# A change to a kernel

A Trainium2 kernel in raw Bass. Each change is traced through the code before it is run; then its result is given, and at the end why.

## The inputs

From the reference program:

~~~python
D_MODEL = 1024
BATCH = 1
SEQ = 1024
DEPTH = 1
N_META = 16
EPS = 1e-6
MLA_HEADS = 8
Q_LORA_RANK = 384
KV_LORA_RANK = 256
QK_NOPE_DIM = 128
QK_ROPE_DIM = 64
V_HEAD_DIM = 128
MLA_WIDTH = MLA_HEADS * V_HEAD_DIM
ROPE_THETA = 10000.0
Q_BLOCK = 128
HGRN_KEY_DIM = 128
HGRN_HEADS = D_MODEL // HGRN_KEY_DIM
HGRN_VAL_DIM = D_MODEL // HGRN_HEADS
HGRN_K_WIDTH = HGRN_HEADS * HGRN_KEY_DIM
HGRN_V_WIDTH = HGRN_HEADS * HGRN_VAL_DIM
CHUNK = 64
SUB_CHUNK = 16
N_SUB = CHUNK // SUB_CHUNK
HGRN_PAD = CHUNK - N_META
D_FF = -(-8 * D_MODEL // (3 * 256)) * 256
IN_SIZES = [Q_LORA_RANK, KV_LORA_RANK, QK_ROPE_DIM,
            HGRN_K_WIDTH, HGRN_K_WIDTH, HGRN_K_WIDTH, HGRN_V_WIDTH, HGRN_V_WIDTH,
            D_MODEL, D_MODEL]
IN_WIDTH = int(sum(IN_SIZES))
IN_SPLIT = [int(v) for v in np.cumsum(IN_SIZES)[:-1]]
kernel_name = "hybrid_mla_hgrn2_gated_encoder"
_drawn_inputs = setup_inputs
def setup_inputs(seed: int = 0) -> dict:
    key = jax.random.key(seed)
    ks = jax.random.split(key, 20)
    f32 = jnp.float32
    nrm = lambda k, shape, fan_in: jax.random.normal(k, shape, f32) * fan_in ** -0.5
    gain = lambda k, shape: 1.0 + 0.02 * jax.random.normal(k, shape, f32)
    return {
        "x": jax.random.normal(ks[0], (BATCH, SEQ, D_MODEL), f32),
        "meta_tokens": jax.random.normal(ks[1], (N_META, D_MODEL), f32),
        "g_mix_pre": gain(ks[2], (DEPTH, D_MODEL)),
        "w_in": nrm(ks[3], (DEPTH, D_MODEL, IN_WIDTH), D_MODEL),
        "g_cq": gain(ks[4], (DEPTH, Q_LORA_RANK)),
        "g_ckv": gain(ks[5], (DEPTH, KV_LORA_RANK)),
        "w_uq": nrm(ks[6], (DEPTH, Q_LORA_RANK, MLA_HEADS * (QK_NOPE_DIM + QK_ROPE_DIM)), Q_LORA_RANK),
        "w_ukv": nrm(ks[7], (DEPTH, KV_LORA_RANK, MLA_HEADS * (QK_NOPE_DIM + V_HEAD_DIM)), KV_LORA_RANK),
        "lb_logits": 0.1 * jax.random.normal(ks[8], (DEPTH + 1, 2, HGRN_K_WIDTH), f32),
        "g_hgrn": gain(ks[9], (DEPTH, HGRN_VAL_DIM)),
        "w_o": nrm(ks[10], (DEPTH, D_MODEL, D_MODEL), D_MODEL),
        "g_mix_post": gain(ks[11], (DEPTH, D_MODEL)),
        "g_ffn_pre": gain(ks[12], (DEPTH, D_MODEL)),
        "w_gate": nrm(ks[13], (DEPTH, D_MODEL, D_FF), D_MODEL),
        "w_up": nrm(ks[14], (DEPTH, D_MODEL, D_FF), D_MODEL),
        "w_down": nrm(ks[15], (DEPTH, D_FF, D_MODEL), D_FF),
        "g_ffn_post": gain(ks[16], (DEPTH, D_MODEL)),
    }
def setup_inputs(seed=0):
    import zlib
    import numpy as np
    out = dict(_drawn_inputs(seed))
    spreads = {}
    factors = {'meta_tokens': 2.798,
     'g_cq': 8.0,
     'g_ckv': 8.0,
     'lb_logits': 22.475,
     'g_hgrn': 25.128,
     'g_mix_post': 3.428,
     'g_ffn_pre': 3.474,
     'g_ffn_post': 17.473}
    for name, (base, spread) in spreads.items():
        noise = np.random.default_rng([zlib.crc32(name.encode()), seed]).standard_normal(out[name].shape)
        drawn = base * np.exp(spread * noise) if base else spread * noise
        out[name] = __import__('jax').numpy.asarray(drawn.astype(out[name].dtype))
    for name, factor in factors.items():
        out[name] = (out[name] * factor).astype(out[name].dtype)
    return out
~~~

## The kernel

This version passes the check below. Parts that the changes do not touch are left out, as marked.

~~~python
from contextlib import ExitStack
import numpy as np
import concourse.bass as bass
from concourse import mybir
F32 = mybir.dt.float32
F32R = mybir.dt.float32r
U32 = mybir.dt.uint32
ACT = mybir.ActivationFunctionType
ALU = mybir.AluOpType
AX = mybir.AxisListType
P = 128
D = 1024
SEQ = 1024
META = 16
L = SEQ + META
EPS = 1e-6
KT = D // P
HEADS = 8
# ... lines 19 to 22 left out
FT = D_FF // P
# ... lines 24 to 27 left out
HALF = 512
# ... lines 29 to 33 left out
class At:
    def __init__(self, base, j=None, step=1):
        self.base, self.j, self.step = base, j, step
    def count(self, per, k, lag=0):
        n = (self.base - lag) * per + k
        return n if self.j is None else self.j * (per * self.step) + n
    def index(self):
        return self.base if self.j is None else self.j * self.step + self.base
class Signal:
    def __init__(self, sem, per):
        self.sem, self.per = sem, per
    def wait(self, eng, at, k, lag=0):
        n = at.count(self.per, k, lag)
        if at.j is None and n <= 0:
            return
        assert at.j is not None or n > 0
        eng.wait_ge(self.sem, n)
# ... lines 51 to 56 left out
        self.raw, self.hi, self.lo = (sb(f"w_{n}", [P, 2 * KT * P], dt)
                                      for n, dt in (("raw", F32), ("hi", F32R), ("lo", F32R)))
        self.sem_in = [Signal(t.sem(f"w_in{i}"), 3 * 16) for i in range(2)]
        self.hi_done, self.lo_done = Signal(t.sem("w_hi_done"), 6), Signal(t.sem("w_lo_done"), 6)
# ... lines 61 to 70 left out
def normalize_and_values(nc, t, hn_hi, hn_lo, weights):
    with ExitStack() as c:
        def sb(name, shape, dt=F32):
            return c.enter_context(nc.sbuf_tensor(name, shape, dt))
        X = sb("X", [P, KT, L])
        square = [t.raw[:, i * L:(i + 1) * L] for i in range(2)]
        square_sum, rs = t.raw[:, 2 * L:3 * L], t.raw[:, 3 * L:4 * L]
# ... lines 78 to 85 left out
        bank = [c.enter_context(nc.psum_tensor(f"n_bank{i}", [P, HALF], F32)) for i in range(BANKS)]
        sem = t.sem
        consts_in, lb_in = sem("consts_in"), sem("lb_in")
        x_in = [sem(f"x_in{k}") for k in range(KT)]
# ... lines 90 to 205 left out
                def weight_lo(part):
                    i = part % 2
                    pool.wait_ge(vw_hi_done, part + 1)
                    pool.tensor_tensor(vw_lo[i], vw_raw[i], vw_hi[i].bitcast(F32), ALU.subtract
                                       ).then_inc(vw_lo_done, 1)
# ... lines 211 to 251 left out
FWD, BWD = 0, 1
# ... lines 253 to 256 left out
        self.after = [sum(len(x) for x in chunks[:s + 1]) for s in range(6)]
# ... lines 258 to 287 left out
def hgrn_heads(nc, t, hn_hi, hn_lo, weights):
    with ExitStack() as c:
        def sb(name, shape, dt=F32):
            return c.enter_context(nc.sbuf_tensor(name, shape, dt))
        w_raw, w_hi, w_lo, w_in, w_hi_done, w_lo_done = weights.of_blocks()
# ... lines 293 to 297 left out
        q, gate = sb("q", [P, SEQ]), sb("gate", [P, SEQ])
# ... lines 299 to 307 left out
        square = sb("o_square", [P, HALF])
        rs = square
        r = sb("r", [P, HALF])
        waited = sb("waited", [P, 1])
        bank = [c.enter_context(nc.psum_tensor(f"h_bank{i}", [P, HALF], F32)) for i in range(8)]
        ends_bank, in_bank, o_bank, u_bank = bank[4:8]
        def signal(name, per):
            return Signal(t.sem(name), per)
# ... lines 316 to 318 left out
        key_done, q_done, gate_done, sums_done = (signal("key_done", 2), signal("q_done", 1),
                                                  signal("gate_done", 2), signal("sums_done", 2))
# ... lines 321 to 325 left out
        o_done, o_squared, o_summed = signal("o_done", 2), signal("o_squared", 2), signal("o_summed", 2)
# ... lines 327 to 342 left out
        def place(dd, name, g=0):
# ... lines 344 to 437 left out
                def weight_hi(p, s):
                    w_in[s % 2].wait(act, p, 16 * (s // 2 + 1))
                    proj_done.wait(act, p, projections(p).after[s - 2] if s >= 2 else 0)
                    act.copy(w_hi[s % 2][:], w_raw[s % 2][:]).then_inc(w_hi_done.sem, 1)
# ... lines 442 to 604 left out
                def weight_lo(p, s):
                    w_hi_done.wait(dve, p, s + 1)
                    dve.tensor_tensor(w_lo[s % 2][:], w_raw[s % 2][:], w_hi[s % 2][:].bitcast(F32),
                                      ALU.subtract).then_inc(w_lo_done.sem, 1)
# ... lines 609 to 722 left out
def dram_head(x, i):
    return x[bass.ds(i, 1)].rearrange("a p n -> (a p) n")
# ... lines 725 to 727 left out
class Latents:
    def __init__(self, t, weights, memory, semaphores):
        def sb(name, shape, dt=F32):
# ... lines 731 to 736 stand in the diff
        self.table = sb("rope_table", [P, L])
        self.weights = (*(x[0] for x in weights.blocks()),
                        signal("aw_in", 16), signal("aw_hi_done", 1), signal("aw_lo_done", 1))
def latents(nc, t, lat):
    with ExitStack() as c:
        def sb(name, shape, dt=F32):
            return c.enter_context(nc.sbuf_tensor(name, shape, dt))
        w_raw = [sb(f"lw_raw{i}", [P, KVT, HALF]) for i in range(2)]
        w_hi = [sb(f"lw_hi{i}", [P, KVT, HALF], F32R) for i in range(2)]
        w_lo = [sb(f"lw_lo{i}", [P, KVT, HALF], F32R) for i in range(2)]
        aw_raw, aw_hi, aw_lo, aw_in, aw_hi_done, aw_lo_done = lat.weights
        TILES = [("ckv", 0), ("ckv", 1), ("cq", 0), ("cq", 1), ("cq", 2)]
# ... lines 749 to 751 left out
        square = {x: sb(f"l_square_{x[0]}{x[1]}", [P, width[x[0]]]) for x in TILES}
        rs = {n: sb(f"rs_{n}", [P, width[n]]) for n in ("ckv", "cq")}
        hi, lo = ({n: lat.parts[n, x] for n in ("ckv", "cq")} for x in ("hi", "lo"))
        turned = sb("kr_turned", [P, L])
        stage = [sb(f"mv_stage{i}", [P, HALF]) for i in range(2)]
        bank = [c.enter_context(nc.psum_tensor(f"l_bank{i}", [P, HALF], F32)) for i in range(8)]
        sum_banks = {"cq": bank[3:5], "ckv": bank[5:8]}
        sem = t.sem
        w_in, table_in = [sem(f"lw_in{i}") for i in range(2)], sem("table_in")
        w_hi_done, w_lo_done = sem("lw_hi_done"), sem("lw_lo_done")
# ... lines 762 to 770 left out
        with nc.Block() as block:
# ... lines 772 to 798 left out
                def weight_hi(b):
                    act.wait_ge(w_in[b], 16)
                    act.copy(w_hi[b][:], w_raw[b][:]).then_inc(w_hi_done, 1)
# ... lines 802 to 862 left out
            def _(pe):
# ... lines 864 to 877 left out
                for u, (half, tile) in enumerate(units):
# ... lines 879 to 883 left out
                    for k in range(KVT):
                        last = three(pe, bank[5 + u % 3][:], hi["ckv"][:, k, cols], lo["ckv"][:, k, cols],
                                     w_hi[half][:, k, :], w_lo[half][:, k, :], k == 0, k == KVT - 1)
                    last.then_inc(v_done, 1)
def attention_heads(nc, t, weights, lat, used):
# ... lines 889 to 894 stand in the diff
        table = lat.table
        w_raw, w_hi, w_lo, w_in, w_hi_done, w_lo_done = lat.weights
        q_nope = {(x, i): sb(f"q_nope_{x}{i}", [P, HALF], F32R) for x in both_parts for i in range(2)}
# ... lines 898 to 901 left out
        TILES, QS = TT + 1, HALF // P
# ... lines 903 to 910 left out
        sums, sums_tail, inv = ([sb(f"{n}{i}", [P, QS]) for i in range(2)] for n in ("sums", "sums_tail", "inv"))
        minus_scale = sb("minus_scale", [P, 1])
        RING = 3
# ... lines 914 to 920 stand in the diff
        first, second = s_bank[0][:, 0:HALF], s_bank[0][:, HALF:2 * HALF]
        PIECES = [("k", 2 * QT, KVT, ckv, a, w, out) for (a, w), out in zip(CHUNKS3, (first, second, tail_bank[:]))]
# ... lines 923 to 925 left out
        NP_ = len(PIECES)
        OF_SEGMENT = (range(5), range(5, 7))
        BY_ACT = [i for i, piece in enumerate(PIECES) if not piece[0].startswith("rope")]
        def signal(name, per):
            return Signal(t.sem(name), per)
        cleared = t.sem("attention_cleared")
        v_in, v_hi_done, v_lo_done = signal("av_in", 32), signal("av_hi_done", 1), signal("av_lo_done", 1)
        piece_done, piece_hi, piece_read = (signal("a_piece", NP_), signal("a_piece_hi", len(BY_ACT)),
                                            signal("a_read", NP_))
# ... lines 935 to 937 left out
        exp_done, sum_done, inv_done, p_done = (signal(n, 2 * QS) for n in ("exp_done", "sum_done", "inv_done",
                                                                            "p_done"))
# ... lines 940 to 946 stand in the diff
            with eng.Fori(0, HEADS // 2 - 1) as j:
                both(At(2, j, 2), At(1, j, 2))
# ... lines 949 to 954 left out
        with nc.Block() as block:
            @block.sync
            def _(sp):
                for s in used:
                    sp.sem_clear(s)
                def both(p, h):
# ... lines 961 to 969 left out
                    if h is not None:
                        hh = h.index()
                        for i in range(2):
# ... lines 973 to 975 left out
                            sp.dma_start(rec[i][:], dram_head(t.d_r, hh)[:, cols]).then_inc(gate_in[i].sem, 16)
                    if p is not None:
                        w_hi_done.wait(sp, p, 1)
# ... lines 979 to 991 stand in the diff
# ... lines 992 to 1004 left out
                    pool.tensor_tensor(v["lo", par][:], v_raw, v["hi", par][:].bitcast(F32), ALU.subtract
                                       ).then_inc(v_lo_done.sem, 1)
                def both(p, h):
                    for which, (cur, nxt) in enumerate(segments(p, h)):
                        if p is not None:
                            if which == 0:
                                values(p)
                            else:
                                weights(p, 2)
                        if cur is not None:
# ... lines 1015 to 1021 stand in the diff
            def _(act):
                def weights(at, k):
# ... lines 1024 to 1032 left out
                        act.copy(k_nope["hi", par][:, a:a + w], src[:, 0:w]).then_inc(piece_hi.sem, 1)
# ... lines 1034 to 1037 left out
                    act.copy(q_nope["hi", half][:], src).then_inc(piece_hi.sem, 1)
                def fold_high(p, half):
                    fold_done.wait(act, p, half + 1)
                    act.copy(q_rope["hi", half][:], o_bank[:]).then_inc(fold_hi.sem, 1)
# ... lines 1042 to 1045 left out
                    act.copy(v["hi", par][:], v_raw).then_inc(v_hi_done.sem, 1)
# ... lines 1047 to 1056 left out
                def high(cur, k):
                    h, i = cur
                    e = i * TILES + k
                    turn_done.wait(act, h, e + 1)
# ... lines 1061 to 1067 stand in the diff
                                piece(p, i)
# ... lines 1069 to 1073 left out
                    for j in range(QS):
# ... lines 1075 to 1080 left out
                        if j == 1 and p is not None:
                            if which == 0:
# ... lines 1083 to 1088 stand in the diff
                iterations(act, both)
            @block.vector
            def _(dve):
# ... lines 1092 to 1097 left out
                        dve.tensor_tensor(k_nope["lo", par][:, a:a + w], src[:, 0:w],
                                          k_nope["hi", par][:, a:a + w].bitcast(F32),
                                          ALU.subtract).then_inc(piece_read.sem, 1)
# ... lines 1101 to 1103 left out
                        dve.tensor_tensor(q_nope["lo", half][:], src, q_nope["hi", half][:].bitcast(F32),
                                          ALU.subtract).then_inc(piece_read.sem, 1)
# ... lines 1106 to 1112 left out
                    dve.tensor_tensor(q_rope["lo", half][0:ROPE, :], o_bank[0:ROPE, :],
                                      q_rope["hi", half][0:ROPE, :].bitcast(F32), ALU.subtract
                                      ).then_inc(fold_lo.sem, 1)
# ... lines 1116 to 1144 left out
                def low(cur, k):
                    h, i = cur
                    p_hi.wait(dve, h, i * TILES + k + 1)
# ... lines 1148 to 1154 stand in the diff
                    if cur is not None:
# ... lines 1156 to 1159 left out
                    for j in range(QS):
# ... lines 1161 to 1164 left out
                        if nxt is not None:
                            find_shift(nxt, j)
# ... lines 1167 to 1178 stand in the diff
                        segment(cur, nxt, p, which)
                iterations(dve, both)
            @block.tensor
            def _(pe):
# ... lines 1183 to 1250 left out
                def multiply(cur, k, p=None):
                    h, i = cur
                    par = h.base % 2
                    if k == 0:
                        v_lo_done.wait(pe, h, 1)
                        gated.wait(pe, h, i)
                        if p is not None:
                            fold_lo.wait(pe, p, i + 1)
                    p_lo.wait(pe, h, i * TILES + k + 1)
                    three(pe, o_bank[:], v["hi", par][:, k, :], v["lo", par][:, k, :],
                          turned_hi[k % RING][:], turned_lo[k % RING][:], k == 0,
                          k == TILES - 1).then_inc(pv_done.sem, 1)
                def segment(cur, nxt, p, which):
# ... lines 1264 to 1283 left out
                    if cur is not None:
                        multiply(cur, TILES - 1)
                def both(p, h):
# ... lines 1287 to 1293 stand in the diff
        def shared(*tensors):
            with ExitStack() as place:
# ... lines 1296 to 1321 stand in the diff
        y_sum, h_sum = silu, sq_sum
        out_sum_bank, h_sum_bank = bank[2], bank[3]
        sem = t.sem
        w_in = [sem(f"fw_in{i}") for i in range(2)]
# ... lines 1326 to 1332 stand in the diff
        o_scaled, h_done, h_squared, h_added, h_summed, h_rs = (
            sem(n) for n in ("out_scaled", "h_done", "h_squared", "h_added", "h_summed", "h_rs"))
        n_done, n_hi, n_lo, h_out, h_zeroed = sem("n_done"), sem("n_hi"), sem("n_lo"), sem("h_out"), sem("h_zeroed")
        def signal(name, per):
            return Signal(sem(name), per)
        gate_done, up_done, sig_done, silu_done, prod_done, hid_hi, hid_lo = (
            signal(n, 1) for n in ("ffn_gate_done", "ffn_up_done", "ffn_sig_done", "ffn_silu_done",
                                   "ffn_prod_done", "hidden_hi_done", "hidden_lo_done"))
# ... lines 1341 to 1343 left out
        f_scaled, out_added, stored = sem("f_scaled"), sem("result_added"), sem("result_stored")
# ... lines 1345 to 1382 left out
        with nc.Block() as block:
            @block.sync
            def _(sp):
# ... lines 1386 to 1406 left out
                def load_out(b):
                    if b > 2:
                        sp.wait_ge(w_hi_done, b - 2)
                        sp.wait_ge(w_lo_done, b - 2)
                    sp.dma_start(w_raw[b % 2][:], t.d["w_out"][b % KT]).then_inc(w_in[b % 2], 16)
# ... lines 1412 to 1426 stand in the diff
                    load_out(b)
# ... lines 1428 to 1453 left out
            def _(pool):
                def add_square(e):
                    m = e % KT
                    if m == 0:
                        return
                    pool.wait_ge(o_squared, e + 1)
                    if m == 1 and e > KT:
                        pool.wait_ge(o_summed, 1)
                    if m > 1:
# ... lines 1463 to 1476 stand in the diff
            def _(act):
                def weight_hi(per, at, s, k):
                    act.wait_ge(w_in[k % 2], landed(per, at, s, k))
                    act.copy(w_hi[k % 2][:], w_raw[k % 2][:]).then_inc(w_hi_done, 1)
                def feed(s):
                    def tile(at, beside):
                        up_done.wait(act, at, 1, lag=1)
                        weight_hi(2, at, s, 1)
                        gate_done.wait(act, at, 1)
                        prod_done.wait(act, at, 1, lag=1)
                        act.activation(silu[:], gate_bank[:], ACT.Sigmoid).then_inc(sig_done.sem, 1)
                        weight_hi(2, at, s, 2)
                        beside()
                        prod_done.wait(act, at, 1)
                        act.copy(hidden["hi"][:, bass.ds(at.index() - s * FT, 1), :],
                                 prod[:].unsqueeze(1)).then_inc(hid_hi.sem, 1)
                    return tile
# ... lines 1494 to 1520 left out
                def weight_hi_out(b):
                    act.wait_ge(w_in[b % 2], 16 * ((b + 1) // 2))
                    if b >= 2:
                        act.wait_ge(o_done, b - 1)
                    act.copy(w_hi[b % 2][:], w_raw[b % 2][:]).then_inc(w_hi_done, 1)
# ... lines 1526 to 1532 left out
                def o_inverse_rms(s):
# ... lines 1534 to 1545 stand in the diff
                    act.copy(h[s][:, m, :], bank[b % 2][:]).then_inc(o_copied, 1)
                    if b >= 2:
                        before = b - 2
                        act.wait_ge(o_added, before // KT * (KT - 1) + max(before % KT, 1))
                    act.activation(square[b % 2][:], bank[b % 2][:], ACT.Square).then_inc(o_squared, 1)
                def square_h(m):
                    act.wait_ge(h_done, m + 1)
                    act.activation(h_square[0][m], h[0][:, m, :], ACT.Square).then_inc(h_squared, 1)
                def normed_hi(m):
                    act.wait_ge(n_done, m + 1)
                    act.copy(acts[0]["hi"][:, m, :], normed[m % 2]).then_inc(n_hi, 1)
                def square_h_step(i, pair):
                    act.wait_ge(h_done, pair.count(2, KT + i + 1))
                    act.wait_ge(h_added, pair.count(2, KT + i - 1))
                    src = h[1][:, bass.ds(pair.index() * 2 + i, 1), :]
                    act.activation(h_square[1][i].unsqueeze(1), src, ACT.Square).then_inc(h_squared, 1)
                def normed_hi_step(i, pair):
                    act.wait_ge(n_done, pair.count(2, KT + i + 1))
# ... lines 1564 to 1596 stand in the diff
                act.wait_ge(out_added, KT)
# ... lines 1598 to 1601 left out
            def _(dve):
# ... lines 1603 to 1614 left out
                        dve.tensor_tensor(hidden["lo"][:, f, :], prod[:].unsqueeze(1),
                                          hidden["hi"][:, f, :].bitcast(F32), ALU.subtract
                                          ).then_inc(hid_lo.sem, 1)
# ... lines 1618 to 1623 left out
                def finish(i, pair):
# ... lines 1625 to 1628 left out
                    dve.scalar_tensor_tensor(out=y[:, m, :], in0=y[:, m, :], scalar=gain, in1=rs[:].unsqueeze(1),
                                             op0=ALU.mult, op1=ALU.mult).then_inc(f_scaled, 1)
                    dve.wait_ge(f_scaled, pair.count(2, i + 1))
# ... lines 1632 to 1642 stand in the diff
                                             ).then_inc(o_scaled, 1)
                    dve.wait_ge(o_scaled, e)
                    dve.tensor_tensor(h[s][:, m, :], h[s][:, m, :], x_res[:, m, :], ALU.add).then_inc(h_done, 1)
                def add_square(src):
                    dve.tensor_tensor(h_sum[:], h_sum[:], src, ALU.add).then_inc(h_added, 1)
# ... lines 1648 to 1651 left out
                    dve.tensor_tensor(acts[s]["lo"][:, m, :], normed[i].unsqueeze(1),
                                      acts[s]["hi"][:, m, :].bitcast(F32), ALU.subtract).then_inc(n_lo, 1)
# ... lines 1654 to 1676 left out
                def clear_h_sum(s):
                    if s:
                        dve.wait_ge(h_summed, s)
                    dve.memset(h_sum[:], 0.0).then_inc(h_zeroed, 1)
                    dve.wait_ge(h_zeroed, s + 1)
                def weight_lo_out(b):
# ... lines 1683 to 1695 stand in the diff
                    residual(0, slice(m, m + 1), t.gain("mix_post", m), m + 1)
# ... lines 1697 to 1707 left out
                for m in range(KT + 1):
                    if m < KT:
                        if m >= 2:
                            dve.wait_ge(n_lo, m - 1)
                        normalize(0, m % 2, slice(m, m + 1), t.gain("ffn_pre", m))
# ... lines 1713 to 1724 stand in the diff
                pairs(dve, 0, pair)
# ... lines 1726 to 1728 left out
                tiles(dve, 1, feed(1), ("one", nothing), ("one", clear_sum), ("over", finish))
# ... lines 1730 to 1732 left out
                for m in range(KT + 1):
                    if m < KT:
                        dve.scalar_tensor_tensor(out=y[:, m, :], in0=y[:, m, :], scalar=t.gain("ffn_post", m),
                                                 in1=rs[:], op0=ALU.mult, op1=ALU.mult).then_inc(f_scaled, 1)
                    if m and m - 1 not in BY_POOL:
# ... lines 1738 to 1746 stand in the diff
                def feed(s):
# ... lines 1748 to 1754 stand in the diff
                        beside()
                    return tile
# ... lines 1757 to 1776 left out
                def project(b, between=(None, None)):
                    s = b // KT
                    if b:
                        pe.wait_ge(w_lo_done, b)
# ... lines 1781 to 1788 stand in the diff
                            between[1]()
                    last.then_inc(o_done, 1)
                def add_up_o(s):
                    pe.wait_ge(o_added, (KT - 1) * (s + 1))
                    if s:
                        pe.wait_ge(o_rs, 2)
                    pe.matmul(out_sum_bank[:], t.const("ones"), y_sum[:], start=True, stop=True).then_inc(o_summed, 1)
                def add_up_h(s):
                    pe.wait_ge(h_added, KT * (s + 1))
                    if s:
                        pe.wait_ge(h_rs, 2)
                    pe.matmul(h_sum_bank[:], t.const("ones"), h_sum[:], start=True, stop=True).then_inc(h_summed, 1)
# ... lines 1801 to 1810 stand in the diff
                pairs(pe, 1, down(1))
# ... lines 1812 to 1815 left out
    def sem(self, name):
        handle = self.sems.enter_context(self.nc.semaphore(name))
        self.taken.append(handle)
        return handle
# ... lines 1820 to 1822 left out
    def const(self, name):
        i = [n for n, _ in CONSTS].index(name)
        return self.consts[:, i * P:(i + 1) * P]
# ... lines 1826 to 1844 left out
def bass_hybrid_encoder_layer(nc, d, out):
    with ExitStack() as ctx:
        early = ExitStack()
        t = Shared(nc, early)
# ... lines 1849 to 1855 stand in the diff
        t.d_r = nc.dram_tensor("hgrn_out", (HEADS, P, SEQ), F32, kind="Internal").ap()
        t.consts = ctx.enter_context(nc.sbuf_tensor("consts", [P, N_CONSTS], F32))
# ... lines 1858 to 1861 left out
        weights = Weights(t, lambda name, shape, dt: ctx.enter_context(nc.sbuf_tensor(name, shape, dt)))
        with nc.sbuf_tensor("raw", [P, 6 * L], F32) as raw:
            t.raw = raw
            with nc.sbuf_tensor("hn_hi", [P, KT, L], F32R) as hn_hi, nc.sbuf_tensor("hn_lo", [P, KT, L], F32R) as hn_lo:
                normalize_and_values(nc, t, hn_hi, hn_lo, weights)
                hgrn_heads(nc, t, hn_hi, hn_lo, weights)
            with ExitStack() as of_attention:
# ... lines 1869 to 1877 stand in the diff
# ... lines 1878 to 1884 left out
    at = np.cumsum([0, Q_RANK, KV_RANK, ROPE] + [D] * 7)
# ... lines 1886 to 1902 left out
    tiles = lambda m, n, k: np.stack([moving_last(np.asarray(m)[:, i * P:(i + 1) * P], k, P) for i in range(n)])
# ... lines 1904 to 1913 left out
        np.full((P, 1), EPS, np.float32)], axis=1)
# ... lines 1915 to 1927 left out
~~~

## The check

Each version is built for the chip and then run in the instruction-level simulator with its race detector on. The run must end, and the outputs must be finite and agree with the reference within bounds. A version can fail by a data race, a semaphore race, a deadlock, NaN or inf, wrong values, a read of memory that it has not written, or a refusal by the build. The simulator fills memory that was never written with NaN and refuses most reads of bytes that still belong to an earlier tile. The race detector takes semaphore waits and drains, with what follows from them, as order. Queue order serves between TensorE's matmuls and transposes, except in the row-tile case below; on another engine it does not order a compute instruction's write after an earlier compute instruction's read, whatever the distance. It also counts as data races, when nothing orders them, two engines on one PSUM bank and 32-partition quadrant, reads included; two matmuls from different row tiles of one tiling mode into one bank and quadrant; and two Pool instructions in which different Q7 cores both read or both write the same 16 partitions, the cores being counted from each operand's start partition. A wait on an engine's compute instruction covers its earlier compute instructions. Most reads of SBUF or PSUM bytes last written under another tensor's name are refused, padding included.

## Change 1, to the kernel above

~~~diff
--- before.py
+++ after.py
@@ -731,6 +731,10 @@
             return memory.enter_context(t.nc.sbuf_tensor(name, shape, dt))
         def signal(name, per):
             return Signal(semaphores.enter_context(t.nc.semaphore(name)), per)
+        self.mixed_first = sb("mixed_first", [P, KT, HALF])
+        with ExitStack() as place:
+            self.mixed_parts = {x: place.enter_context(t.nc.sbuf_tensor(f"mixed_first_{x}", [P, KT, HALF], F32R))
+                                for x in ("hi", "lo")}
         self.parts = {(n, x): sb(f"{n}_{x}", [P, k, w], F32R)
                       for n, k, w in (("cq", QT, SEQ), ("ckv", KVT, LK)) for x in ("hi", "lo")}
         self.kr = sb("kr_pair", [P, L], F32R)
@@ -889,6 +893,7 @@
     with ExitStack() as c:
         def sb(name, shape, dt=F32):
             return c.enter_context(nc.sbuf_tensor(name, shape, dt))
+        mixed_second = sb("mixed_second", [P, HALF])
         both_parts = ("hi", "lo")
         cq, ckv = ({x: lat.parts[n, x] for x in both_parts} for n in ("cq", "ckv"))
         kr = lat.kr
@@ -914,7 +919,8 @@
         turned_hi = [sb(f"prob_hi{i}", [P, HALF], F32R) for i in range(RING)]
         turned_lo = [sb(f"prob_lo{i}", [P, HALF], F32R) for i in range(RING)]
         rec = [sb(f"rec{i}", [P, HALF]) for i in range(2)]
-        mixed = [sb(f"mixed{i}", [P, HALF]) for i in range(2)]
+        def mixed(h, i):
+            return mixed_second[:].unsqueeze(1) if i else lat.mixed_first[:, bass.ds(h.index(), 1), :]
         s_bank = [c.enter_context(nc.psum_tensor(f"a_scores{i}", [P, 2 * HALF], F32)) for i in range(2)]
         bank = [c.enter_context(nc.psum_tensor(f"a_bank{i}", [P, HALF], F32)) for i in range(4)]
         tail_bank, turn_bank, o_bank = bank[0], bank[1:3], bank[3]
@@ -940,7 +946,8 @@
         turn_done, p_hi, p_lo, pv_done = (signal(n, 2 * TILES) for n in ("turn_done", "p_hi", "p_lo", "pv_done"))
         gated, mix_done = signal("gated", 2), signal("mix_done", 2)
         gate_in = [signal(f"gate_in{i}", 32) for i in range(2)]
-        mixed_out = [signal(f"mixed_out{i}", 16) for i in range(2)]
+        mixed_out = signal("mixed_out", 16)
+        first_hi, first_lo = t.sem("mixed_first_hi"), t.sem("mixed_first_lo")
         def iterations(eng, both):
             both(At(0), None)
             both(At(1), At(0))
@@ -979,13 +986,9 @@
                         w_lo_done.wait(sp, p, 1)
                         sp.dma_start(w_raw[:], dram_block(t.d["w_head"], p.index() + 1)).then_inc(w_in.sem, 16)
                     if h is not None:
-                        for i in range(2):
-                            mix_done.wait(sp, h, i + 1)
-                            sp.dma_start(dram_head(t.d_mixed, hh)[:, i * HALF:(i + 1) * HALF],
-                                         mixed[i][:]).then_inc(mixed_out[i].sem, 16)
+                        mix_done.wait(sp, h, 2)
+                        sp.dma_start(dram_head(t.d_mixed, hh), mixed_second[:]).then_inc(mixed_out.sem, 16)
                 iterations(sp, both)
-                for i in range(2):
-                    sp.wait_ge(mixed_out[i].sem, 16 * HEADS)
             @block.gpsimd
             def _(pool):
                 pool.memset(minus_scale[:], -SM_SCALE).then_inc(cleared, 1)
@@ -1015,7 +1018,7 @@
                             x, i = cur
                             gated.wait(pool, x, i + 1)
                             gate_in[i].wait(pool, x, 32)
-                            pool.tensor_tensor(mixed[i][:], mixed[i][:], rec[i][:], ALU.add
+                            pool.tensor_tensor(mixed(x, i), mixed(x, i), rec[i][:].unsqueeze(1), ALU.add
                                                ).then_inc(mix_done.sem, 1)
                 iterations(pool, both)
             @block.scalar
@@ -1061,7 +1064,13 @@
                     pv_done.wait(act, h, e + 1 - RING)
                     act.copy(turned_hi[k % RING][:], turn_bank[k % 2][:]).then_inc(p_hi.sem, 1)
                 act.preload_act_table_set("natural_log_exp_and_others")
+                def split_high(k):
+                    if k == 0:
+                        piece_done.wait(act, At(HEADS - 1), NP_)
+                    mix_done.wait(act, At(k), 1)
+                    act.copy(lat.mixed_parts["hi"][:, k, :], lat.mixed_first[:, k, :]).then_inc(first_hi, 1)
                 def segment(cur, nxt, p, which):
+                    last = p is None
                     if p is not None:
                         for i in OF_SEGMENT[which]:
                             if i in BY_ACT:
@@ -1083,6 +1092,8 @@
                                 values(p)
                             else:
                                 weights(p, 2)
+                        if last:
+                            split_high(which * QS + j)
                 def both(p, h):
                     for which, (cur, nxt) in enumerate(segments(p, h)):
                         segment(cur, nxt, p, which)
@@ -1148,7 +1159,12 @@
                     dve.tensor_tensor(turned_lo[k % RING][:], turn_bank[k % 2][:],
                                       turned_hi[k % RING][:].bitcast(F32), ALU.subtract
                                       ).then_inc(p_lo.sem, 1)
+                def split_low(k):
+                    dve.wait_ge(first_hi, k + 1)
+                    dve.tensor_tensor(lat.mixed_parts["lo"][:, k, :], lat.mixed_first[:, k, :],
+                                      lat.mixed_parts["hi"][:, k, :].bitcast(F32), ALU.subtract).then_inc(first_lo, 1)
                 def segment(cur, nxt, p, which):
+                    last = p is None
                     if p is not None:
                         for i in OF_SEGMENT[which]:
                             piece(p, i)
@@ -1167,12 +1183,16 @@
                             normalize(nxt, j)
                         if cur is not None and 2 * j + 3 < TILES:
                             low(cur, 2 * j + 3)
+                        if last:
+                            split_low(which * QS + j)
                     if cur is not None:
                         h, i = cur
                         pv_done.wait(dve, h, (i + 1) * TILES)
                         gate_in[i].wait(dve, h, 32)
-                        mixed_out[i].wait(dve, h, 16, lag=1)
-                        dve.tensor_tensor(mixed[i][:], o_bank[:], gate[i][:], ALU.mult).then_inc(gated.sem, 1)
+                        if i:
+                            mixed_out.wait(dve, h, 16, lag=1)
+                        dve.tensor_tensor(mixed(h, i), o_bank[:].unsqueeze(1), gate[i][:].unsqueeze(1), ALU.mult
+                                          ).then_inc(gated.sem, 1)
                 dve.wait_ge(cleared, 4)
                 def both(p, h):
                     for which, (cur, nxt) in enumerate(segments(p, h)):
@@ -1287,7 +1307,8 @@
                     for which, (cur, nxt) in enumerate(segments(p, h)):
                         segment(cur, nxt, p, which)
                 iterations(pe, both)
-def output_and_ffn(nc, t, weights):
+    return mixed_out.sem
+def output_and_ffn(nc, t, weights, mixed_first, mixed_out):
     with ExitStack() as c:
         def sb(name, shape, dt=F32):
             return c.enter_context(nc.sbuf_tensor(name, shape, dt))
@@ -1296,26 +1317,30 @@
                 return [place.enter_context(nc.sbuf_tensor(n, shape, dt)) for n, shape, dt in tensors]
         both_parts = ("hi", "lo")
         h2_last, = shared(("h2_second", [P, KT, HALF], F32))
-        acts = [{x: sb(f"ffn_in{i}_{x}", [P, KT, HALF], F32R) for x in both_parts} for i in range(2)]
+        ffn_in = {(0, "hi"): sb("ffn_in0_hi", [P, KT, HALF], F32R)}
         w_raw, w_hi, w_lo = weights.blocks()
         square = [sb(f"f_square{i}", [P, HALF]) for i in range(2)]
-        rs = sb("f_rs", [P, HALF])
+        rs, silu = sb("f_rs", [P, HALF]), sb("silu", [P, HALF])
+        sb("of_raw", [P, 6 * L - KT * HALF - 4 * HALF])
+        y = sb("ffn_out", [P, KT, HALF])
+        for i, x in ((1, "hi"), (1, "lo"), (0, "lo")):
+            ffn_in[i, x] = sb(f"ffn_in{i}_{x}", [P, KT, HALF], F32R)
+        acts = [{x: ffn_in[i, x] for x in both_parts} for i in range(2)]
         mixed_hi2, first_squares, x_res, mixed_lo2, h_first, squares, _, normed, rs2 = shared(
             ("mixed_second_hi", [P, KT, HALF], F32R), ("h_squares", [P, FT - 2 * KT, HALF], F32),
             ("x_res", [P, KT, HALF], F32), ("mixed_second_lo", [P, KT, HALF], F32R),
             ("h_first", [P, KT, HALF], F32), ("h_squares_ring", [P, 2, HALF], F32),
             ("unused", [P, FT - 2 * KT - 5, HALF], F32), ("normed", [P, 2, HALF], F32), ("f_rs2", [P, HALF], F32))
         hidden = {x: sb(f"hidden_{x}", [P, FT, HALF], F32R) for x in both_parts}
-        y = sb("ffn_out", [P, KT, HALF])
-        silu, prod, sq_sum = sb("silu", [P, HALF]), sb("prod", [P, HALF]), sb("square_sum", [P, HALF])
+        prod, sq_sum = sb("prod", [P, HALF]), sb("square_sum", [P, HALF])
         h2 = square
         bank = [c.enter_context(nc.psum_tensor(f"f_bank{i}", [P, HALF], F32)) for i in range(8)]
         gate_bank, up_bank, y_bank, sum_bank = bank[4], bank[5], bank[6:8], bank[2]
-        mixed = [acts[1], {"hi": mixed_hi2, "lo": mixed_lo2}]
+        mixed = [mixed_first, {"hi": mixed_hi2, "lo": mixed_lo2}]
         h = [h_first[:], y[:]]
         x_res, rs2 = x_res[:], rs2[:]
-        mixed_raw = [y[:], x_res]
-        MIXED_LOADS = [(0, 0, 2), (0, 2, 2), (0, 4, 4), (1, 0, 4), (1, 4, 4)]
+        mixed_raw = x_res
+        MP_ = KT // 2
         ring = [squares[:, i, :] for i in range(2)]
         h_square = {0: [first_squares[:, m, :] for m in range(FT - 2 * KT)] + ring, 1: ring}
         normed = [normed[:, i, :] for i in range(2)]
@@ -1326,7 +1351,7 @@
         w_hi_done, w_lo_done = sem("fw_hi_done"), sem("fw_lo_done")
         OUT_BLOCKS = 2 * KT
         FFN_BLOCKS = 2 * FT + 3 * KT
-        m_in = [sem(f"m_in{i}") for i in range(len(MIXED_LOADS))]
+        m_in = [sem(f"m_in{i}") for i in range(2)]
         x_in, m_hi, m_lo = sem("xres_in"), sem("m_hi"), sem("m_lo")
         o_done, o_copied, o_squared, o_added, o_summed, o_rs = (
             sem(f"out_{n}") for n in ("done", "copied", "squared", "added", "summed", "rs"))
@@ -1412,15 +1437,17 @@
                 def store_h(s):
                     sp.wait_ge(h_done, KT * (s + 1))
                     sp.dma_start(t.d_h2[:, :, s * HALF:(s + 1) * HALF], h[s]).then_inc(h_out, 16)
-                for i, (half, first, n) in enumerate(MIXED_LOADS):
-                    src = t.d_mixed[first:first + n, :, half * HALF:(half + 1) * HALF].rearrange("k p n -> p k n")
-                    sp.dma_start(mixed_raw[half][:, first:first + n, :], src).then_inc(m_in[i], 16)
-                    if i < 2:
-                        load_out(i + 1)
-                sp.wait_ge(m_hi, 2 * KT)
-                sp.wait_ge(m_lo, 2 * KT)
-                sp.dma_start(x_res, t.d["x"][:, :, 0:HALF]).then_inc(x_in, 16)
-                for b in range(3, OUT_BLOCKS):
+                load_out(1)
+                load_out(2)
+                sp.wait_ge(mixed_out, 16 * HEADS)
+                for i in range(2):
+                    src = t.d_mixed[i * MP_:(i + 1) * MP_].rearrange("k p n -> p k n")
+                    sp.dma_start(mixed_raw[:, i * MP_:(i + 1) * MP_, :], src).then_inc(m_in[i], 16)
+                    load_out(i + 3)
+                for b in range(5, OUT_BLOCKS):
+                    if b == 6:
+                        sp.wait_ge(m_lo, KT)
+                        sp.dma_start(x_res, t.d["x"][:, :, 0:HALF]).then_inc(x_in, 16)
                     if b == OUT_BLOCKS - 2:
                         store_h(0)
                         sp.dma_start(x_res, t.d["x"][:, :, HALF:SEQ]).then_inc(x_in, 16)
@@ -1463,14 +1490,19 @@
                         pool.wait_ge(o_added, e // KT * (KT - 1) + m - 1)
                     pool.tensor_tensor(y_sum[:], (square[(e - 1) % 2] if m == 1 else y_sum)[:], square[e % 2][:],
                                        ALU.add).then_inc(o_added, 1)
-                for e in range(OUT_BLOCKS):
+                def weight_lo(count, i):
+                    pool.wait_ge(w_hi_done, count)
+                    pool.tensor_tensor(w_lo[i][:], w_raw[i][:], w_hi[i][:].bitcast(F32),
+                                       ALU.subtract).then_inc(w_lo_done, 1)
+                for e in range(OUT_BLOCKS - 1):
                     add_square(e)
                 pool.wait_ge(w_lo_done, OUT_BLOCKS - 1)
-                with pool.Fori(0, FFN_BLOCKS) as j:
+                weight_lo(OUT_BLOCKS, 0)
+                add_square(OUT_BLOCKS - 1)
+                weight_lo(OUT_BLOCKS + 1, 1)
+                with pool.Fori(0, FFN_BLOCKS - 1) as j:
                     for i in range(2):
-                        pool.wait_ge(w_hi_done, 2 * j + (OUT_BLOCKS + i))
-                        pool.tensor_tensor(w_lo[i][:], w_raw[i][:], w_hi[i][:].bitcast(F32),
-                                           ALU.subtract).then_inc(w_lo_done, 1)
+                        weight_lo(2 * j + (OUT_BLOCKS + 2 + i), i)
                 for m in BY_POOL:
                     add_last(pool, "pool", m)
             @block.scalar
@@ -1534,12 +1566,9 @@
                     inverse_rms_of(rs[:], out_sum_bank, o_summed, o_scaled, o_rs, s)
                 def h_inverse_rms(s):
                     inverse_rms_of(rs2, h_sum_bank, h_summed, n_done, h_rs, s)
-                def mixed_hi(q):
-                    half, k = q // KT, q % KT
-                    for i, (of_half, first, n) in enumerate(MIXED_LOADS):
-                        if of_half == half and first <= k < first + n:
-                            act.wait_ge(m_in[i], 16)
-                    act.copy(mixed[half]["hi"][:, k, :], mixed_raw[half][:, k, :]).then_inc(m_hi, 1)
+                def mixed_hi(k):
+                    act.wait_ge(m_in[k // MP_], 16)
+                    act.copy(mixed_hi2[:, k, :], mixed_raw[:, k, :]).then_inc(m_hi, 1)
                 def projected(b):
                     s, m = b // KT, b % KT
                     act.wait_ge(o_done, b + 1)
@@ -1564,33 +1593,40 @@
                     act.copy(acts[1]["hi"][:, bass.ds(pair.index() * 2 + i, 1), :], normed[i].unsqueeze(1)
                              ).then_inc(n_hi, 1)
                 act.preload_act_table_set("natural_log_exp_and_others")
-                for q in range(3):
-                    mixed_hi(q)
                 weight_hi_out(1)
-                for q in range(3, 2 * KT):
-                    mixed_hi(q)
                 beside = {0: [lambda m=m: square_h(m) for m in (0, 1)],
                           1: [lambda m=m: square_h(m) for m in (2, 3, 4, 5)],
-                          2: [lambda m=m: square_h(m) for m in (6, 7)], 3: [lambda: h_inverse_rms(0)],
-                          4: [lambda m=m: normed_hi(m) for m in (0, 1, 2)],
-                          5: [lambda m=m: normed_hi(m) for m in (3, 4, 5)],
-                          6: [lambda m=m: normed_hi(m) for m in (6, 7)]}
-                for b in range(OUT_BLOCKS):
-                    if 2 <= b + 1 < OUT_BLOCKS:
+                          2: [lambda m=m: square_h(m) for m in (6, 7)], 4: [lambda: h_inverse_rms(0)]}
+                for b in range(KT + 5):
+                    if b:
                         weight_hi_out(b + 1)
-                    elif b + 1 == OUT_BLOCKS:
-                        act.wait_ge(o_done, b)
-                        weight_hi(2, At(0), 0, 0)
                     if b == KT:
                         o_inverse_rms(0)
                     projected(b)
+                    if b in (2, 4):
+                        for k in range(MP_):
+                            mixed_hi((b - 2) // 2 * MP_ + k)
                     if b >= KT:
                         for step in beside.get(b - KT, []):
                             step()
+                weight_hi_out(KT + 6)
+                normed_hi(0)
+                normed_hi(1)
+                weight_hi_out(KT + 7)
+                normed_hi(2)
+                projected(KT + 5)
+                normed_hi(3)
+                normed_hi(4)
+                projected(KT + 6)
+                act.wait_ge(o_done, KT + 7)
+                weight_hi(2, At(0), 0, 0)
+                for m in range(5, KT):
+                    normed_hi(m)
+                projected(KT + 7)
                 act.wait_ge(h_out, 16)
                 act.wait_ge(o_done, OUT_BLOCKS)
-                tiles(act, 0, feed(0), ("one", lambda: o_inverse_rms(1)), ("over", square_h_step), ("one", nothing),
-                      ("one", lambda: h_inverse_rms(1)), ("over", normed_hi_step))
+                tiles(act, 0, feed(0), ("one", nothing), ("one", lambda: o_inverse_rms(1)), ("over", square_h_step),
+                      ("one", nothing), ("one", lambda: h_inverse_rms(1)), ("over", normed_hi_step))
                 act.wait_ge(h_out, 32)
                 pairs(act, 0, down(0))
                 tiles(act, 1, feed(1), ("one", nothing), ("one", lambda: inverse_rms(0)))
@@ -1632,11 +1668,10 @@
                     dve.wait_ge(h2_in[i], pair.count(16, 16))
                     dve.tensor_tensor(y[:, m, :], y[:, m, :], h2[i][:].unsqueeze(1), ALU.add
                                       ).then_inc(out_added, 1)
-                def mixed_lo(q):
-                    dve.wait_ge(m_hi, q + 1)
-                    dve.tensor_tensor(mixed[q // KT]["lo"][:, q % KT, :], mixed_raw[q // KT][:, q % KT, :],
-                                      mixed[q // KT]["hi"][:, q % KT, :].bitcast(F32), ALU.subtract
-                                      ).then_inc(m_lo, 1)
+                def mixed_lo(k):
+                    dve.wait_ge(m_hi, k + 1)
+                    dve.tensor_tensor(mixed_lo2[:, k, :], mixed_raw[:, k, :], mixed_hi2[:, k, :].bitcast(F32),
+                                      ALU.subtract).then_inc(m_lo, 1)
                 def residual(s, m, gain, e):
                     dve.scalar_tensor_tensor(out=h[s][:, m, :], in0=h[s][:, m, :], scalar=gain,
                                              in1=rs[:].unsqueeze(1), op0=ALU.mult, op1=ALU.mult
@@ -1683,13 +1718,13 @@
                     dve.wait_ge(w_hi_done, b)
                     dve.tensor_tensor(w_lo[b % 2][:], w_raw[b % 2][:], w_hi[b % 2][:].bitcast(F32),
                                       ALU.subtract).then_inc(w_lo_done, 1)
-                for q in range(2 * KT):
-                    mixed_lo(q)
-                    if q == 2:
-                        weight_lo_out(1)
+                weight_lo_out(1)
                 clear_h_sum(0)
                 for b in range(2, KT + 2):
                     weight_lo_out(b)
+                    if b in (3, 5):
+                        for k in range(MP_):
+                            mixed_lo((b - 3) // 2 * MP_ + k)
                 dve.wait_ge(o_rs, 2)
                 dve.wait_ge(x_in, 16)
                 for m in range(KT):
@@ -1713,12 +1748,12 @@
                     if m:
                         dve.wait_ge(n_hi, m)
                         normed_lo(0, (m - 1) % 2, slice(m - 1, m))
-                    if m in (3, 6):
-                        weight_lo_out(KT + 6 + (m == 6))
+                    if m in (0, 3):
+                        weight_lo_out(KT + 6 + (m == 3))
                 clear_h_sum(1)
                 dve.wait_ge(h_out, 16)
-                tiles(dve, 0, feed(0), ("one", nothing), ("over", residual_step), ("one", last_square),
-                      ("one", nothing), ("over", normalize_step))
+                tiles(dve, 0, feed(0), ("one", nothing), ("one", nothing), ("over", residual_step),
+                      ("one", last_square), ("one", nothing), ("over", normalize_step))
                 dve.wait_ge(h_summed, 2)
                 dve.memset(sq_sum[:], 0.0).then_inc(zeroed, 1)
                 dve.wait_ge(zeroed, 1)
@@ -1738,9 +1773,11 @@
                         add_last(dve, "dve", m - 1)
             @block.tensor
             def _(pe):
-                def multiply(out, slot, x, tile, first, last):
+                def multiply(out, slot, x, tile, first, last, by_lo=False):
                     n = len(tile)
                     for k in range(n):
+                        if by_lo:
+                            pe.wait_ge(n_lo, k + 1)
                         ins = three(pe, out[:], w_hi[slot][:, k, :], w_lo[slot][:, k, :], x["hi"][:, tile[k], :],
                                     x["lo"][:, tile[k], :], first and k == 0, last and k == n - 1)
                     return ins
@@ -1748,7 +1785,8 @@
                     def tile(at, beside):
                         pe.wait_ge(w_lo_done, up_to(2, at, s, 0))
                         silu_done.wait(pe, at, 1, lag=1)
-                        multiply(gate_bank, 0, acts[s], range(KT), True, True).then_inc(gate_done.sem, 1)
+                        multiply(gate_bank, 0, acts[s], range(KT), True, True,
+                                 at.j is None and at.base == 0).then_inc(gate_done.sem, 1)
                         pe.wait_ge(w_lo_done, up_to(2, at, s, 1))
                         prod_done.wait(pe, at, 1, lag=1)
                         multiply(up_bank, 1, acts[s], range(KT), True, True).then_inc(up_done.sem, 1)
@@ -1781,8 +1819,8 @@
                     if b >= 2:
                         pe.wait_ge(o_squared, b - 1)
                     for k in range(KT):
-                        if b % KT == 0:
-                            pe.wait_ge(m_lo, s * KT + k + 1)
+                        if b == KT:
+                            pe.wait_ge(m_lo, k + 1)
                         last = three(pe, bank[b % 2][:], w_hi[b % 2][:, k, :], w_lo[b % 2][:, k, :],
                                      mixed[s]["hi"][:, k, :], mixed[s]["lo"][:, k, :], k == 0, k == KT - 1)
                         if k == between[0]:
@@ -1801,10 +1839,9 @@
                 for m in range(KT):
                     project(m)
                 for m in range(KT):
-                    project(KT + m, {0: (4, lambda: add_up_o(0)), 4: (0, lambda: add_up_h(0))}.get(m, (None, None)))
-                pe.wait_ge(n_lo, KT)
-                add_up_o(1)
-                tiles(pe, 0, feed(0), *[("one", nothing)] * (KT + 1), ("one", lambda: add_up_h(1)))
+                    project(KT + m, {0: (4, lambda: add_up_o(0)), 4: (6, lambda: add_up_h(0))}.get(m, (None, None)))
+                tiles(pe, 0, feed(0), ("one", lambda: add_up_o(1)), *[("one", nothing)] * (KT + 1),
+                      ("one", lambda: add_up_h(1)))
                 pairs(pe, 0, down(0))
                 pe.wait_ge(n_lo, 2 * KT)
                 tiles(pe, 1, feed(1), ("one", lambda: add_up(0)))
@@ -1849,7 +1886,7 @@
         t.d = d
         t.d_v = nc.dram_tensor("values", (P, TT + 1, D), F32, kind="Internal").ap()
         t.d_mv = nc.dram_tensor("attention_values", (P, TT + 1, D), F32, kind="Internal").ap()
-        t.d_mixed = nc.dram_tensor("mixed", (HEADS, P, SEQ), F32, kind="Internal").ap()
+        t.d_mixed = nc.dram_tensor("mixed", (HEADS, P, HALF), F32, kind="Internal").ap()
         t.d_h2 = nc.dram_tensor("h2", (P, KT, SEQ), F32, kind="Internal").ap()
         t.out = out
         t.d_ga = nc.dram_tensor("gate_out", (HEADS, P, SEQ), F32, kind="Internal").ap()
@@ -1869,9 +1906,9 @@
                 lat = Latents(t, weights, of_attention, ctx)
                 latents(nc, t, lat)
                 used, t.sems = list(t.taken), ctx
-                attention_heads(nc, t, weights, lat, used)
+                mixed_out = attention_heads(nc, t, weights, lat, used)
         early.close()
-        output_and_ffn(nc, t, weights)
+        output_and_ffn(nc, t, weights, lat.mixed_parts, mixed_out)
 def columns(v, n):
     return np.asarray(v).reshape(n, P).T
 def moving_last(w, n, m):
~~~

### Trace

1. Diff, in order.
- Latents: adds `mixed_first` (16384 B) and `mixed_parts` hi/lo, placed and released before `cq`/`ckv` take those bytes.
- Attention: `mixed_second`, `mixed(h, i)`; one `mixed_out`; new `first_hi`, `first_lo`; SP stores only the second half; Pool/DVE operands become 3-D; `split_high`, `split_low` run in the last head.
- Output layout: `ffn_in*`, `silu`, `y` move, `of_raw` is new; `mixed[0]` is the carried pair.
- Output SP: loads reordered, `mixed_out` wait moved here. Pool: `add_square(15)` goes after `weight_lo(OUT_BLOCKS, 0)`. ACT and DVE: blocks reordered, tile lists shifted by one. PE: `by_lo` waits, `add_up_o(1)` moved into FFN tile 0, `add_up_h` moved.
- DRAM `d_mixed` is halved; `mixed_out` and the parts are passed on.

2. Do the carried parts survive? Let A be the start of `raw`. `raw` takes 6*1040*4 = 24960 B and `mixed_first` 16384, so the parts occupy A+41344..74112. In the output phase: `ffn_in0_hi` 16384, four 2048 B tiles to 24576, `of_raw` (6240-4096-2048 = 96 elements) 384 to 24960, `y` to 41344. `ffn_in1_hi/lo` then match the parts exactly. They are written only in late FFN tiles, after ACT's `act.wait_ge(o_done, OUT_BLOCKS)`. PE reads them under their own names. The layout holds.

3. May the parts overwrite `cq`/`ckv` in head 7? `split_high(0)` waits `piece_done` at 8*NP_, after the last projection reading them. `kr` starts past 32768 B of these parts. DVE follows through `first_hi`. For k = 0, 3, 7 the `mix_done` counts are 1, 7, 15. Count 15 needs DVE's product for (7, 0) at the end of segment 0, while k=7 is asked at the end of segment 1. No cycle.

4. Is the last `mixed_second` store safe across the phase boundary? SP waits `mixed_out` 128 before loading `x_res`. `mixed_hi2`, which lies over those bytes, is written only after `m_in`. The early writes (`square`, `h_first`, `y_sum`) lie elsewhere. DVE's `lag=1` wait guards reuse between heads.

5. Does the out-projection deadlock? SP issues loads 1 and 2, then the mixed halves with loads 3 and 4. ACT b=2 does `mixed_hi` 0..3, b=4 does 4..7. DVE does `mixed_lo` after blocks 3 and 5. SP before load 6 waits `m_lo` 8, which needs `w_hi_done` 5, given by ACT at b=4 from load 5. Later, DVE at m=0 makes lo block 14 and at m=3 block 15; ACT issues `weight_hi_out(15)` before `normed_hi(2)`, which m=3 needs. All are met.

6. Pool's counts: `weight_lo` takes 16 and 17, then the loop at j=0 takes 18 and 19; the total stays 2*FFN_BLOCKS. `projected(15)` asks `o_added` for before=13, 7+5 = 12; adds through e=14 give 7+6 = 13. So delaying `add_square(15)` does not stall ACT.

7. Tile lists: ACT has rms at tile 1, squares at 2..9, second rms at 11, normed at 12..19. DVE matches. PE has `add_up_h(1)` at tile 10. `normed[0]` shares bytes with `hidden["lo"]` tile 19 (22+19 = 41), last used at tile 18; `normed[1]` with tile 20, last used at 19. DVE's write of a hidden lo follows `hid_hi`, which follows ACT's wait on that tile's `prod_done`. The details of the DVE step are left out, and nothing printed breaks here.

8. The removed PE block held `pe.wait_ge(n_lo, KT)` and then `add_up_o(1)`, ahead of every FFN tile. The `n_lo` part is replaced by `pe.wait_ge(n_lo, k + 1)` for k=0..7 in tile 0's gate product. What did the place of `add_up_o(1)` guard? It reads `y_sum[:]`, and the unchanged line is `y_sum, h_sum = silu, sq_sum`. So `y_sum` is the buffer `silu`, still one tile after the layout change.

9. First FFN tile now. PE: gate product with `.then_inc(gate_done.sem, 1)`, up product, then `beside()`, which is `add_up_o(1)`: it waits `o_added` 14 and `o_rs` 2 and reads `silu`. ACT in tile 0: the lag waits vanish (n <= 0), `weight_hi(2, at, s, 1)`, `gate_done.wait(act, at, 1)`, then `act.activation(silu[:], gate_bank[:], ACT.Sigmoid)`. Does any wait put that write after PE's read? `gate_done` = 1 is raised by an instruction earlier than the summing matmul, so it does not cover it. ACT's `o_inverse_rms(1)`, which waits `o_summed`, comes in tile 1. Before the change PE issued the sum ahead of the gate product, and the same wait covered it.

10. Does something earlier on ACT cover it? Its waits before the tile include `h_out` 16, `o_done` 16, `w_in`, `n_done` 8 and `o_added` 12. None follows `o_summed` 2. Pool is exposed as well: `add_square(15)` writes `y_sum` after `weight_lo(16)`. Of Pool's counts, PE's gate product needs only `w_lo_done` 16, which precedes that add, and `projected(15)` only raises `o_squared` for it. Thus Pool's last read and write of `y_sum` is unordered with ACT's Sigmoid write into `silu`. The Trainium skill's overview states that engines run in parallel and synchronise only through semaphores, so nothing else orders them.

11. Ranking: the `silu`/`y_sum` conflict is present on every schedule, because the ordering edge is absent; timing decides only whether values also break. Steps 2 to 7 show no earlier certain failure. The forecast is a data race in FFN tile 0: ACT's write against Pool's last sum and PE's `add_up_o(1)`.

Verdict before the run: it fails with a data race (chance of passing: 4 in 100).

### Result

The version failed with a data race.

~~~text
RaceCondition: Single-core race (core 0)
WRITE(silu) without proper synchronization with prior op WRITE(silu) which is Pool instruction #76, but this WRITE is only synchronized with Pool instructions through #75.
Prior Instruction I-8836 :  PL TensorTensor wait:S[out_added]>=13 out=[dt.float32@silu_set:[[512, 128], [1, 512]]] in=[dt.float32@silu_set:[[512, 128], [1, 512]], dt.float32@f_square1_set:[[512, 128], [1, 512]]] op=AluOpType.add  update:S[out_added]++1
Current Instruction I-9038 : ACT Activation wait:S[ffn_gate_done]>=1 out=[dt.float32@silu_set:[[512, 128], [1, 512]]] in=[dt.float32@f_bank4_set:[[512, 128], [1, 512]], 0, 1, 0] func=ActivationFunctionType.Sigmoid  update:S[ffn_sig_done]++1
~~~

## Trying a fix

Steps 9 and 10 found it: I-8836, Pool #76, is `add_square(15)` waiting `out_added` 13; I-9038 is tile 0's Sigmoid behind only `ffn_gate_done` 1. Both write `silu`. The unused 2048-byte slot can hold `y_sum`, separating both sum accesses from Sigmoid.

~~~diff
--- before.py
+++ after.py
@@ -1327,9 +1327,9 @@
             ffn_in[i, x] = sb(f"ffn_in{i}_{x}", [P, KT, HALF], F32R)
         acts = [{x: ffn_in[i, x] for x in both_parts} for i in range(2)]
-        mixed_hi2, first_squares, x_res, mixed_lo2, h_first, squares, _, normed, rs2 = shared(
+        mixed_hi2, first_squares, x_res, mixed_lo2, h_first, squares, y_sum, normed, rs2 = shared(
             ("mixed_second_hi", [P, KT, HALF], F32R), ("h_squares", [P, FT - 2 * KT, HALF], F32),
             ("x_res", [P, KT, HALF], F32), ("mixed_second_lo", [P, KT, HALF], F32R),
             ("h_first", [P, KT, HALF], F32), ("h_squares_ring", [P, 2, HALF], F32),
-            ("unused", [P, FT - 2 * KT - 5, HALF], F32), ("normed", [P, 2, HALF], F32), ("f_rs2", [P, HALF], F32))
+            ("out_square_sum", [P, HALF], F32), ("normed", [P, 2, HALF], F32), ("f_rs2", [P, HALF], F32))
         hidden = {x: sb(f"hidden_{x}", [P, FT, HALF], F32R) for x in both_parts}
         prod, sq_sum = sb("prod", [P, HALF]), sb("square_sum", [P, HALF])
@@ -1345,5 +1345,5 @@
         h_square = {0: [first_squares[:, m, :] for m in range(FT - 2 * KT)] + ring, 1: ring}
         normed = [normed[:, i, :] for i in range(2)]
-        y_sum, h_sum = silu, sq_sum
+        h_sum = sq_sum
         out_sum_bank, h_sum_bank = bank[2], bank[3]
         sem = t.sem
~~~

The sum no longer shares bytes with Sigmoid, and PE keeps its late `add_up_o(1)`. With FT 22 the unused slot is exactly one tile, so no address moves. It lies under `hidden["lo"]` tile 18, written long after tile 1's wait on `o_summed`, and far above `mixed_second`. No count changes. The remaining risks are a left-out use of `y_sum` and a second race in the shifted tile lists. Chance of passing: 84 in 100.

The patched version passed the check.

The run confirms that the check finds no race left once the sum has its own tile; the patched version was not run on a chip. The patch cures the fault: Pool's last add and PE's late `add_up_o(1)` no longer touch the bytes that Sigmoid writes. It adds no wait and keeps every overlap of the change, giving up only the spare tile. That the new tile lies clear of `mixed_second` rests partly on left-out lines. No other printed place needs the same mend.

## Why change 1 failed

Order between engines comes only from semaphores, as the Trainium skill's architecture overview states, and the message shows that no wait before Sigmoid reached Pool's last add. Before the change PE issued `add_up_o(1)`, with its wait for `o_added` 14, ahead of the gate product, so `gate_done` covered Pool's add and PE's read alike. On a chip Sigmoid may overwrite the sum before PE reads it, giving a wrong inverse RMS for the second half (not run).

The trace in hindsight. The forecast was right. Steps 8 to 10 decided it, and they hold: the shared buffer, the moved `add_up_o(1)`, and `w_lo_done` 16 preceding the last Pool add. The recounts hold as well: `o_added` 12 needed against 13 given, bytes 41344 to 74112, and tile 19 at slot 41. The result confirms Pool's write against ACT's write. PE's read of `silu` against the same Sigmoid, also named in step 11, is in no message but follows from the code. The patched version has neither conflict. Its pass also settles, for the simulator, the doubts of steps 2 to 7. Step 4 on the placement of `mixed_second` and step 7 on the hidden-lo write rested partly on left-out lines.

To carry over. When a reduction is moved later past a product whose semaphore releases another engine, look up every alias of its input buffer and check that the waits ahead of the next writer still cover the last add and the reducing read.
